# A change to a kernel

A Trainium2 kernel in raw Bass. Each change is traced through the code before it is run; then its result is given, and at the end why.

## The inputs

From the reference program:

~~~python
D_MODEL = 1024
BATCH = 1
SEQ = 512
DEPTH = 2
N_META = 16
MLA_HEADS = 8
Q_LORA = 384
KV_LORA = 256
QK_NOPE = 64
QK_ROPE = 32
V_HEAD = 64
ROPE_THETA = 10000.0
Q_BLOCK = 128
HG_HEADS = 4
HG_KDIM = 128
HG_VDIM = 128
HG_CHUNK = 64
D_FF = 2816
EPS = 1e-6
NEG_BIG = -1e30
F_MIN = 1e-20
MLA_WIDTH = MLA_HEADS * V_HEAD
HG_FWIDTH = HG_HEADS * HG_KDIM
HG_WIDTH = HG_HEADS * HG_VDIM
IN_SPLITS = (Q_LORA, KV_LORA, QK_ROPE, HG_FWIDTH, HG_FWIDTH, HG_WIDTH, HG_WIDTH, D_MODEL, D_MODEL)
D_IN = sum(IN_SPLITS)
DEPTH_2 = 1
SSM_WIDTH = D_MODEL // 2
SSM_GROUP = 16
SSM_GROUPS = SSM_WIDTH // SSM_GROUP
SSM_STATE = 64
N_HEADS = 8
HEAD_DIM = 64
ATTN_WIDTH = N_HEADS * HEAD_DIM
KV_DIM = HEAD_DIM
IDX_HEADS = 4
IDX_DIM = 64
INDEX_TOPK = 256
N_BRANCH = 2
D_FF_2 = -(-8 * D_MODEL // (3 * 256)) * 256
RMS_EPS = 1e-6
DT_MIN = 1e-3
DT_MAX = 1e-1
IN_SIZES = (SSM_WIDTH, ATTN_WIDTH, KV_DIM, KV_DIM, IDX_HEADS * IDX_DIM, IDX_DIM, IDX_HEADS, N_BRANCH * D_MODEL)
def setup_inputs(seed=0):
    out = dict(first_inputs(seed))
    for name, value in second_inputs(seed + 1).items():
        if name != "x":
            out[name + "_2"] = value
    return out
def setup_inputs(seed=0):
    import zlib
    import numpy as np
    out = dict(_drawn_inputs(seed))
    spreads = {}
    factors = {'ffn1_norm': 3.308,
     'mix_norm': 3.058,
     'q_norm': 8.0,
     'kv_norm': 8.0,
     'hg_lb_raw': 2.827,
     'hg_norm': 4.759,
     'ffn2_norm': 3.972,
     'norm1_g_2': 4.723,
     'A_re_2': 64.0,
     'A_im_2': 36.392,
     'log_dt_2': 36.976,
     'B_re_2': 51.296,
     'B_im_2': 51.168,
     'C_re_2': 51.352,
     'C_im_2': 51.816,
     'b_glu_2': 44.317,
     'q_norm_g_2': 8.0,
     'k_norm_g_2': 8.0,
     'idx_k_norm_g_2': 7.672,
     'norm2_g_2': 3.569}
    for name, (base, spread) in spreads.items():
        noise = np.random.default_rng([zlib.crc32(name.encode()), seed]).standard_normal(out[name].shape)
        drawn = base * np.exp(spread * noise) if base else spread * noise
        out[name] = __import__('jax').numpy.asarray(drawn.astype(out[name].dtype))
    for name, factor in factors.items():
        out[name] = (out[name] * factor).astype(out[name].dtype)
    return out
~~~

## The kernel

This version passes the check below. Parts that the changes do not touch are left out, as marked.

~~~python
from contextlib import ExitStack
import numpy as np
import concourse.bass as bass
from concourse import mybir
F32 = mybir.dt.float32
F32R = mybir.dt.float32r
I32 = mybir.dt.int32
ALU = mybir.AluOpType
ACT = mybir.ActivationFunctionType
AX = mybir.AxisListType.X
P = 128
D = 1024
KD = D // P
N_META, SEQ = 16, 512
T1 = N_META + SEQ
DEPTH = 2
EPS = 1e-6
HEADS = 8
NOPE, ROPE, VHEAD = 64, 32, 64
QLORA, KVLORA = 384, 256
KQ, KKV = QLORA // P, KVLORA // P
QK = NOPE + ROPE
HG = 4
# ... lines 24 to 26 left out
GRP, STATE, PCH = 32, 64, 16
CH = 8
NCH = SEQ // CH
# ... lines 30 to 34 left out
U_C = U_F1 + FFN_UNITS
U_UQ = U_C + KQ + KKV + 1
# ... lines 37 to 55 left out
LEVELS = 5 + 4 * 8
# ... lines 57 to 59 left out
TT1 = [(0, 16)] + [(16 + 128 * i, 128) for i in range(4)]
TT2 = [(128 * i, 128) for i in range(4)]
C_ID, C_CAUSAL, C_ROT, C_SWAP, C_BD, C_ONES = (128 * i for i in range(6))
# ... lines 63 to 72 left out
V_D, V_BG, V_QG, V_KG, V_IG = 92, 96, 100, 101, 102
NVEC = 104
# ... lines 75 to 82 left out
        self.eng, self.sem, self.base, self.count = eng, sem, 0, 0
# ... lines 84 to 87 left out
def build(nc, a, out):
    with ExitStack() as ctx:
# ... lines 90 to 105 left out
        ah = at("ah", [P, KD, T1], F32R)
        al = at("al", [P, KD, T1], F32R)
# ... lines 108 to 112 left out
        tmp = at("tmp", [P, 6 * T1])
        rstd = at("rstd", [P, T1])
        con = at("con", [P, NCONST])
        vec = at("vec", [P, NVEC])
# ... lines 117 to 135 left out
        R = at("R", [P, 13120])
# ... lines 137 to 140 left out
        ident, causal, rotm, swap, bd64, ones = (cc(o) for o in (C_ID, C_CAUSAL, C_ROT, C_SWAP, C_BD, C_ONES))
# ... lines 142 to 144 left out
        aux45 = ctx.enter_context(nc.psum_tensor("aux45", [P, 2, 512], F32))
        aux67 = ctx.enter_context(nc.psum_tensor("aux67", [P, 2, 512], F32))
        bank = [aux45[:, 0, :], aux45[:, 1, :], aux67[:, 0, :], aux67[:, 1, :]]
        raw_loaded = [ctx.enter_context(nc.semaphore(f"raw_loaded{i}")) for i in range(SPL)]
        h_in = [ctx.enter_context(nc.semaphore(f"h_in{m}")) for m in range(KD)]
# ... lines 150 to 156 stand in the diff
                  "y_done y_sb y_out y_in gl_in gl_act gl_sig gl_hi gl_ready "
                  "n2_sq n2_ss n2_rms n2_inv n2_done f_var pool_step coef_ok rel_done is_done rel_used negm_ok stored").split()}
        uscr = nc.dram_tensor("u_scratch", [SEQ, CH, NCH], F32, kind="Internal").ap()
        yscr = nc.dram_tensor("y_scratch", [SEQ, CH, NCH], F32, kind="Internal").ap()
# ... lines 161 to 165 left out
        def apart(eng):
            eng.sem_inc(S["apart"], 1)
# ... lines 168 to 173 left out
        GS, US, A32, SG, SQ, SQA = range(6)
        SQ2 = (SQ, GS)
        HSQ, HRMS = (SQ, SQA), (GS, SG)
# ... lines 177 to 179 left out
        qT = R[0:QK, 0:4224].rearrange("p (h t) -> p h t", h=HEADS)
        kT = R[0:QK, 4224:8448].rearrange("p (h t) -> p h t", h=HEADS)
        ckr = R[:, 4224:4224 + 5 * T1].rearrange("p (j t) -> p j t", j=5)
        vtok = R[:, 8448:11008].rearrange("p (c v) -> p c v", c=5)
# ... lines 184 to 186 left out
        vT = tmp[:, 0:4 * T1].rearrange("p (j t) -> p j t", j=4)
        vtok2 = R[:, 0:2560].rearrange("p (c v) -> p c v", c=5)
        attnT = R[:, 2560:3072].rearrange("p (h t) -> p h t", h=HG)
# ... lines 190 to 196 left out
        uT = R[:, 0:2048].rearrange("p (j t) -> p j t", j=4)
        q2 = R[:, 2048:4096].rearrange("p (j t) -> p j t", j=4)
        kk2 = R[:, 4096:4608]
        vtk = R[:, 4608:5120].rearrange("p (c v) -> p c v", c=4)
        vw = R[:, 5120:5632]
# ... lines 202 to 207 left out
        WW = [W, spare[:, 0:1024].rearrange("p (g k c) -> p g k c", g=8, k=CH)]
        EE = [E, R[:, 5120:6272].rearrange("p (g k c) -> p g k c", g=8, k=CH + 1)]
        bt = spare[:, 1024:2080]
        WT = R[:, 9344:10368].rearrange("p (g r) -> p g r", g=8)
# ... lines 212 to 220 left out
        yT = R[:, 7168:9216].rearrange("p (j t) -> p j t", j=4)
        glu = [R[:, 9216 + 512 * i:9728 + 512 * i] for i in range(3)]
        z_out = tmp[:, 2624:3136]
        relb = [ybuf, z_out]
        negq = [negr[:, 64 * i * (i + 1):64 * (i + 1) * (i + 2)] for i in range(4)]
        negm = [negt[:, 64 * i * (i + 1):64 * (i + 1) * (i + 2)] for i in range(4)]
        gates1 = gat[:, :].rearrange("p (m t) -> p m t", t=T1)
        gates2 = gat[:, 0:2 * KD * SEQ].rearrange("p (m t) -> p m t", t=SEQ)
# ... lines 229 to 241 stand in the diff
                self.sem = {}
                for s in "s_done max_done p_done pt_done pt_copied pv_done osb_ok".split():
# ... lines 244 to 257 left out
        def mask1(i, c0, c1):
            st, sz = TT1[i]
# ... lines 260 to 354 left out
            def tables(b):
                for tab, na, nb, xr, xi, kn in ((WW[b % 2], 0, 1, Dr, Di, CH), (EE[b % 2], 2, 3, Cr, Ci, CH + 1)):
                    for g0, n in ((0, 8),) if kn == CH else ((0, 4), (4, 4)):
                        sh = [P, n, kn, PCH]
                        gs = slice(8 * b + g0, 8 * b + g0 + n)
                        part, t = tab[:, g0:g0 + n], bt[:, 0:n * kn * PCH].rearrange("p (g k c) -> p g k c", g=n, k=kn)
                        pstep(nc.gpsimd.tensor_tensor(t, PT[:, nb, gs, 0:kn].unsqueeze(3).broadcast_to(sh),
                                                      xi[:, gs, :].unsqueeze(2).broadcast_to(sh), ALU.mult))
                        pstep(nc.gpsimd.tensor_tensor(part, PT[:, na, gs, 0:kn].unsqueeze(3).broadcast_to(sh),
                                                      xr[:, gs, :].unsqueeze(2).broadcast_to(sh), ALU.mult))
                        add = nc.gpsimd.tensor_tensor(part, part, t, ALU.add)
                        if g0 + n == 8:
                            add.then_inc(S["tab_ok"], 1)
                            tabs[0] += 1
                            pool.wait_ge(S["tab_ok"], tabs[0])
                        else:
                            pstep(add)
                        yield
# ... lines 373 to 396 left out
        def _(pe):
# ... lines 398 to 413 left out
            def norm_sum(t, T, pa=aux45):
                pe.wait_ge(S["x_ready"], t)
                for h in range(2):
                    mm = nc.tensor.matmul(pa[:, h, 0:T // 2], ones, tm(SQA)[:, h * (T // 2):(h + 1) * (T // 2)],
# ... lines 418 to 449 left out
            def attention(A, base, lhs_q, rhs_k, v_of, mask_of, between=None):
                tt, sm = A.tt, A.sem
                ctr = {"r": 0}
                def scores(n):
                    i, h = divmod(n, HEADS)
                    st, sz = tt[i]
                    K = st + sz
# ... lines 457 to 463 left out
                    for b, c0, c1 in parts:
                        mm = nc.tensor.matmul(b[0:sz, 0:c1 - c0], lhs_q(h, st, sz), rhs_k(h, c0, c1), start=True, stop=mask_of(i, c0, c1)[2] is None)
                        m0, m1, msk = mask_of(i, c0, c1)
                        if msk is not None:
                            mm = nc.tensor.matmul(b[0:sz, m0:m1], identr[:, :] if sz == P else ident[0:sz, 0:sz], msk, start=False, stop=True)
# ... lines 469 to 475 left out
                def turn(n):
                    i, h = divmod(n, HEADS)
                    st, sz = tt[i]
                    pe.wait_ge(sm["p_done"], base * A.n + n + 1)
                    apart(pe)
                    for step, chunks in A.rounds:
# ... lines 482 to 484 left out
                        for x, c in enumerate(chunks):
                            ks, kn = tt[c]
                            mm = nc.tensor.transpose(bank[2][0:kn, x * 128:x * 128 + sz], pbuf[n % 2][0:sz, ks:ks + kn], ident[0:sz, 0:sz])
                        mm.then_inc(sm["pt_done"], 1)
                def values(n):
                    i, h = divmod(n, HEADS)
                    st, sz = tt[i]
# ... lines 492 to 496 left out
                    for x in range(i + 1):
                        ks, kn = tt[x]
                        mm = nc.tensor.matmul(bank[3][0:sz, h * 64:h * 64 + 64], ptbuf[n % 2][0:kn, x, 0:sz], v_of(x, kn, h),
                                              start=(x == 0), stop=(x == i))
                    mm.then_inc(sm["pv_done"], 1)
                def turn_out(i):
                    st, sz = tt[i]
                    pe.wait_ge(sm["osb_ok"], base * len(tt) + i + 1)
                    round_free()
                    for j in range(4):
                        mm = nc.tensor.transpose(bank[2][:, j * 128:j * 128 + sz], osb[0:sz, j * 128:(j + 1) * 128], ident[0:sz, 0:sz])
                    mm.then_inc(sm["pt_done"], 1)
                scores(0)
                for n in range(A.n):
# ... lines 511 to 515 left out
                    if n >= 1:
                        values(n - 1)
                    if n >= 2 and (n - 2) % HEADS == HEADS - 1:
# ... lines 519 to 530 stand in the diff
            with pe.Fori(0, DEPTH) as l:
                xb = KD + l * TILES
                ffn(l, U_F1, l * 2, l * TILES, T1, xb)
# ... lines 534 to 541 left out
                for j in range(4):
                    gemm(l, U_UQ + j, KQ, (ah, al), th, ready=(lambda kk: (S["x_ready"], xb + KD + kk + 1)) if j == 0 else None)
                def rotate(u, pa=aux45, src=SG):
                    pe.wait_ge(S["evacuated"], U(l, u) + 1 + PAIRS)
                    for h in range(2):
                        mm = nc.tensor.matmul(pa[:, h, 0:th], rotm, tm(src)[:, h * th:(h + 1) * th], start=True, stop=True)
                    mm.then_inc(S["rot_done"], 1)
# ... lines 549 to 576 stand in the diff
                            if m == 0:
                                lt, rt, n = HK[:, h, st:st + sz], HQ[:, h, st:st + sz], sz
                            else:
# ... lines 580 to 586 stand in the diff
                    if i >= 1:
                        pe.wait_ge(S["s_ready"], l * 5 + i)
                        pe.wait_ge(S["o_evac"], l * 5 + i)
                    for h in range(HG):
                        mm = nc.tensor.transpose(bank[3][0:sz, h * 128:(h + 1) * 128], kh[:, h, 0:sz], ident)
                    mm.then_inc(S["kht_done"], 1)
                    pe.wait_ge(S["merged_lv"], l * LEVELS + lv)
                    for h in range(HG):
                        mm = nc.tensor.matmul(bank[2][:, h * 128:h * 128 + sz], vtok2[0:sz, i, h * 128:(h + 1) * 128],
                                              attnT[0:sz, h, 0:sz], start=True, stop=(i == 0))
                        if i > 0:
                            mm = nc.tensor.matmul(bank[2][:, h * 128:h * 128 + sz], Sst[:, h, :], qt[:, h, 0:sz],
                                                  start=False, stop=True)
                    mm.then_inc(S["o_done"], 1)
                    pe.wait_ge(S["kht_copied"], l * 5 + i + 1)
                    for h in range(HG):
                        mm = nc.tensor.matmul(bank[3][:, h * 128:(h + 1) * 128], khT[0:sz, h, :],
                                              vtok2[0:sz, i, h * 128:(h + 1) * 128], start=True, stop=True)
                    mm.then_inc(S["ds_done"], 1)
                def hg_sum(h):
# ... lines 607 to 609 left out
                    for x in range(2):
                        mm = nc.tensor.matmul((aux45, aux67)[h % 2][:, x, 0:th], ones, tm(HSQ[h % 2])[:, x * th:(x + 1) * th],
# ... lines 612 to 627 left out
            def norm2(j):
# ... lines 629 to 631 left out
                nc.tensor.matmul(bank[0], bd64, tm(SQ, SEQ), start=True, stop=True).then_inc(S["n2_ss"], 1)
            def index_scores(n):
                i, h = n // 4 + 1, n % 4
                st, sz = TT2[i]
# ... lines 636 to 640 left out
            for j in range(13 + EARLY):
# ... lines 642 to 645 left out
                    norm_sum(x2 + KD, SEQ)
                if 6 <= j < 11:
                    norm2(j - 6)
# ... lines 649 to 668 stand in the diff
                    mm = nc.tensor.matmul(bank[2 + g // 4][0:PCH, (g % 4) * 128:(g % 4 + 1) * 128], WW[b % 2][:, g, 0, :],
                                          EE[b % 2][:, g, 0:CH, :].rearrange("p k c -> p (k c)"), start=True, stop=True)
# ... lines 671 to 677 stand in the diff
                if b == 0:
                    pe.wait_ge(S["u_in"], 16 * CH)
                for g in range(8):
                    nc.tensor.matmul(bank[0][:, g * NCH:(g + 1) * NCH], WT[:, g, :], Uc[:, 8 * b + g, :], start=True, stop=True)
                for g in range(8):
                    nc.tensor.matmul(bank[1][0:64, g * NCH:(g + 1) * NCH], WT[:, g, 64:128], Uc[:, 8 * b + g, :], start=True, stop=True)
                    mm = nc.tensor.matmul(bank[1][64:128, g * NCH:(g + 1) * NCH], WT[:, g, 0:64], Uc[:, 8 * b + g, :], start=True, stop=True)
                mm.then_inc(S["x_done"], 1)
                gate2(EARLY + 2 * b + 1)
# ... lines 687 to 692 stand in the diff
                    nc.tensor.matmul(bank[3][:, g * NCH:(g + 1) * NCH], TO[:, g, :], Uc[:, 8 * b + g, :], start=True, stop=False)
                    mm = nc.tensor.matmul(bank[3][:, g * NCH:(g + 1) * NCH], EE[b % 2][:, g, 1:CH + 1, :].rearrange("p k c -> p (k c)"),
# ... lines 695 to 701 stand in the diff
                if PROJ_AT <= n < PROJ_AT + KD:
                    gemm(None, U_PROJ2 + n - PROJ_AT, 4, (ah[:, 4:8, :], al[:, 4:8, :]), th,
                         ready=(lambda kk: (S["yo_ready"], DEPTH * 8 + kk + 1)) if n == PROJ_AT else None)
            pe.wait_ge(S["y_sb"], 4)
            attention(at2, 0, lambda h, st, sz: q2[64 * (h % 2):64 * (h % 2) + 64, h // 2, st:st + sz],
# ... lines 707 to 712 left out
        def _(act):
            act.dma_start(vec[:, :], a["vectors"]).then_inc(S["params_in"], 16)
# ... lines 715 to 781 left out
            def gates_back(l, ub, T, dst, sets):
# ... lines 783 to 785 left out
                act.dma_start(dst, gscr[:, :, 0:T].rearrange("m p t -> p m t")).then_inc(S["gates_in"], 16)
            def merged(l, ub, T, m0):
                for m in range(KD):
# ... lines 789 to 794 stand in the diff
                    i, h = divmod(n, HEADS)
                    st, sz = tt[i]
                    K = st + sz
                    act.wait_ge(sm["max_done"], base * A.n + n + 1)
                    if n >= 2:
                        act.wait_ge(sm["pt_done"], base * (len(A.rounds) + len(tt)) + rounds_until(A, n - 2))
                    if K > 512:
                        src, dst = aux45[0:sz, :, 0:K // 2], pbuf[n % 2][0:sz, 0:K].rearrange("p (a t) -> p a t", a=2)
                    else:
                        src, dst = bank[n % 2][0:sz, 0:K], pbuf[n % 2][0:sz, 0:K]
# ... lines 805 to 818 left out
            act.wait_ge(S["cur_ok"], 1)
            nc.scalar.activation(lbt[:, 1, :], lbt[:, 1, :], ACT.Exp)
            nc.scalar.activation(lbt[:, 2, :], lbt[:, 2, :], ACT.Exp).then_inc(S["act_step"], 1)
            with act.Fori(0, DEPTH) as l:
                nb = 1 + l * NORMS
                act.wait_ge(S["cur_ok"], l + 2)
                ffn(l, U_F1, l * 2, T1, nb, lambda m: gcur[:, KD + m:KD + m + 1], residual)
                for j in range(KQ + KKV):
                    act.wait_ge(S["evacuated"], U(l, U_C + j) + 1 + PAIRS)
                    prep(ckr[:, j, :], pcur[:, j:j + 1], ah[:, j, :], T1)
                    ahead(l, U_C + j)
                rms(nb + 1, T1, QLORA, rstd_q, aux45, 1, QK ** -0.5)
# ... lines 831 to 836 stand in the diff
                    if n == HG_SILU:
                        act.wait_ge(S["evacuated"], U(l, U_HG + 8) + PAIRS)
# ... lines 839 to 841 left out
                    if n == HG_SIG:
                        act.wait_ge(S["evacuated"], U(l, U_HG + 12) + PAIRS)
                        for j in range(4):
# ... lines 845 to 850 stand in the diff
                    while g < 2 * KD and 2 * g + 3 < lv:
                        gate(l, U_GATE, g, T1, l)
                        g += 1
                    act.wait_ge(S["kht_done"], l * 5 + i + 1)
                    nc.scalar.activation(khT[0:sz, :, :], bank[3][0:sz, :].rearrange("p (h k) -> p h k", h=HG),
                                         ACT.Copy).then_inc(S["kht_copied"], 1)
                    act.wait_ge(S["o_done"], l * 5 + i + 1)
                    nc.scalar.activation(HQ[:, :, st:st + sz], bank[2].rearrange("p (h t) -> p h t", h=HG)[:, :, 0:sz],
                                         ACT.Copy, scale=128 ** -0.5).then_inc(S["o_evac"], 1)
# ... lines 860 to 911 left out
            for j in range(6):
                src = q2[:, j, :] if j < 4 else (kk2 if j == 4 else ki2)
# ... lines 914 to 939 left out
            for n in range(12):
                if n % 4 == 0:
                    gates(4 + n // 4, 5 + n // 4)
                K = 128 * (n // 4 + 2)
# ... lines 944 to 948 left out
            def rows_of_chunk(b):
                act.wait_ge(S["wt_done"], b + 1)
                for x in range(2):
                    ins = nc.scalar.activation(WT[:, 4 * x:4 * x + 4, :], bank[x].rearrange("p (g r) -> p g r", g=4), ACT.Copy)
                ins.then_inc(S["wt_copied"], 1)
            rows_of_chunk(0)
            for b in range(4):
# ... lines 956 to 962 left out
                for k in range(CH):
                    act.dma_start(TO[k * PCH:(k + 1) * PCH, :, (CH - 1 - k) * PCH:CH * PCH], MK[:, :, 0:(k + 1) * PCH]).then_inc(S["toep_in"], 16)
                gates(EARLY + 2 * b, EARLY + 2 * b + 2)
                act.wait_ge(S["y_done"], b + 1)
                if b >= 1:
                    act.wait_ge(S["y_out"], 16 * CH * b)
                nc.scalar.activation(ybuf[:, :], bank[3], ACT.Copy).then_inc(S["y_sb"], 1)
# ... lines 970 to 973 left out
                if b < 3:
                    rows_of_chunk(b + 1)
            for x in range(2):
                act.wait_ge(gate_stored[x], (DEPTH * KD + KD) * 16)
# ... lines 978 to 993 stand in the diff
                    nc.scalar.activation(glu[j % 3], glu[j % 3], ACT.Sigmoid, bias=vec[:, V_BG + j:V_BG + j + 1]).then_inc(S["gl_sig"], 1)
                    ahead(None, U_GLU + j)
                j = n - GLU_AT - 4
                if 0 <= j < 4:
                    act.wait_ge(S["gl_in"], 4 + j + 1)
                    nc.scalar.activation(ah[:, 4 + j, 0:SEQ], glu[j % 3], ACT.Copy).then_inc(S["gl_hi"], 1)
# ... lines 1000 to 1002 left out
            act.wait_ge(at2.sem["pt_copied"], len(at2.rounds) + len(TT2))
            for j in range(4):
                nc.scalar.activation(ah[:, j, 0:SEQ], oT[:, j, 0:SEQ], ACT.Copy).then_inc(S["oth"], 1)
# ... lines 1006 to 1010 left out
        def _(dve):
# ... lines 1012 to 1082 left out
            def attention(A, base, out_to, between=None):
# ... lines 1084 to 1086 left out
                def row_max(n):
                    i, h = divmod(n, HEADS)
                    st, sz = tt[i]
                    K = st + sz
                    dve.wait_ge(sm["s_done"], base * A.n + n + 1)
                    src = aux45[0:sz, :, 0:K // 2] if K > 512 else bank[n % 2][0:sz, 0:K]
                    v.tensor_reduce(nmx[0:sz, n:n + 1], src, mybir.AxisListType.XY if K > 512 else AX, ALU.max, negate=True).then_inc(sm["max_done"], 1)
                def copies(n):
                    i, h = divmod(n, HEADS)
                    st, sz = tt[i]
# ... lines 1097 to 1112 left out
                def normalise(i):
                    st, sz = tt[i]
                    dve.wait_ge(sm["pv_done"], base * A.n + (i + 1) * HEADS)
                    step(v.reciprocal(rinv[0:sz, i % 2, :], rsum[0:sz, i % 2, :]))
                    v.tensor_tensor(osb[0:sz, :].rearrange("p (h d) -> p h d", h=HEADS),
                                    bank[3][0:sz, :].rearrange("p (h d) -> p h d", h=HEADS),
                                    rinv[0:sz, i % 2, :].unsqueeze(2).broadcast_to([sz, HEADS, 64]), ALU.mult).then_inc(sm["osb_ok"], 1)
                def copy_out(i):
                    st, sz = tt[i]
                    ctr["r"] += 1
                    dve.wait_ge(sm["pt_done"], rbase + ctr["r"])
                    v.tensor_copy(out_to[:, :, st:st + sz], bank[2].rearrange("p (j t) -> p j t", j=4)[:, :, 0:sz]).then_inc(sm["pt_copied"], 1)
                    dve.wait_ge(sm["pt_copied"], rbase + ctr["r"])
                row_max(0)
                for n in range(A.n):
# ... lines 1128 to 1132 left out
                    if n >= 1 and (n - 1) % HEADS == HEADS - 1:
                        normalise((n - 1) // HEADS)
                    if n >= 2 and (n - 2) % HEADS == HEADS - 1:
# ... lines 1136 to 1145 stand in the diff
                    dve.wait_ge(S["x_ready"], m)
                prep(m, hT[:, m, :], vec[:, V_GAIN + m:V_GAIN + m + 1], xh[:, m, :], xl[:, m, :], T1, m == 0, SQ2[m % 2])
            inv_rms(0, T1, rstd)
            r0, r1 = (vec[:, V_LAYER + 10 * l + 5:V_LAYER + 10 * l + 9] for l in range(2))
            step(v.tensor_tensor(lbt[:, 0, :], r0, r1, ALU.max))
            v.tensor_tensor(lbt[:, 1, :], r0, lbt[:, 0, :], ALU.subtract)
            v.tensor_tensor(lbt[:, 2, :], r1, lbt[:, 0, :], ALU.subtract).then_inc(S["cur_ok"], 1)
            dve.wait_ge(S["act_step"], 1)
# ... lines 1154 to 1170 left out
            with dve.Fori(0, DEPTH) as l:
# ... lines 1172 to 1176 left out
                v.tensor_copy(gcur[:, 3 * KD:], gnx[:, bass.ds(l, 1), :].rearrange("p l n -> p (l n)")).then_inc(S["cur_ok"], 1)
# ... lines 1178 to 1186 left out
                def rope(n, dsts, pa=aux45, src=SG):
                    dve.wait_ge(S["rot_done"], 3 * l + n + 1)
                    v.tensor_tensor(tm(US), tm(src), con[:, C_COS:C_COS + T1], ALU.mult)
                    step(v.tensor_tensor(halves(tm(A32), th), pa[:, :, 0:th], halves(con[:, C_SIN:C_SIN + T1], th), ALU.mult))
                    for x, dst in enumerate(dsts):
                        ins = v.tensor_tensor(dst, tm(US)[32 * (x % 4):32 * (x % 4) + 32, :], tm(A32)[32 * (x % 4):32 * (x % 4) + 32, :], ALU.add)
                    step(ins)
                evac(l, U_C + 5, tm(SG), rstd[:, :], th)
                inv_rms(nb + 2, T1, rstd_kv)
                for j in range(4):
                    dve.wait_ge(S["gemm_done"], U(l, U_UQ + j) + 1 + SPL)
# ... lines 1198 to 1218 stand in the diff
                        evac(l, U_HG + q, hg_dst[q], rstd[:, :], th)
                    if HG_F <= n < HG_F + 4:
                        j = n - HG_F
                        dve.wait_ge(S["hg_act"], l * 12 + 8 + j + 1)
                        step(v.tensor_scalar(HF[:, j, :], HF[:, j, :], pcur[:, 9 + j:10 + j], pcur[:, 5 + j:6 + j], ALU.mult, ALU.add))
# ... lines 1224 to 1233 stand in the diff
                lv = 0
                for i, (st, sz) in enumerate(TT1):
                    nl = sz.bit_length()
                    def blk(x, m, st=st, sz=sz):
                        return x[:, :, st:st + sz].rearrange("p h (b m) -> p h b m", m=m)
                    def merge(m, n, sz=sz):
                        dve.wait_ge(S["lv_done"], l * LEVELS + n + 1)
                        if n >= 1:
                            dve.wait_ge(S["merged_lv"], l * LEVELS + n)
                        apart(dve)
                        dst = attnT[0:sz, :, 0:sz]
                        msk = mask_i[0:sz, m:m + 1, 0:sz]
                        src = bank[n % 2][0:sz, :].rearrange("p (h t) -> p h t", h=HG)
                        if m == 0:
                            v.copy_predicated(dst, msk.broadcast_to([sz, HG, sz]), src[:, :, 0:sz]).then_inc(S["merged_lv"], 1)
                        else:
                            hm = 1 << (m - 1)
                            nb_ = sz // (2 * hm)
                            v.copy_predicated(dst.rearrange("p h (b m) -> p h b m", m=2 * hm)[:, :, :, hm:],
                                              msk.rearrange("p o (b m) -> p o b m", m=2 * hm)[:, :, :, hm:].broadcast_to([sz, HG, nb_, hm]),
                                              src[:, :, 0:sz // 2].rearrange("p h (b m) -> p h b m", m=hm)).then_inc(S["merged_lv"], 1)
                    if i >= 1:
# ... lines 1256 to 1261 stand in the diff
                        hm = 1 << (m - 1)
                        fb = blk(HF, 2 * hm)
                        sb = blk(suf, 2 * hm, 0)
                        if m >= 3:
                            dve.wait_ge(S["lv_done"], l * LEVELS + lv - 1)
                        v.tensor_tensor(qd[m % 2][:, :, 0:sz // 2].rearrange("p h (b m) -> p h b m", m=hm), blk(HQ, 2 * hm)[:, :, :, hm:], fb[:, :, :, hm:], ALU.mult)
                        v.tensor_tensor(blk(kd[m % 2], 2 * hm, 0)[:, :, :, 0:hm], blk(HK, 2 * hm)[:, :, :, 0:hm], sb[:, :, :, 0:hm],
                                        ALU.mult).then_inc(S["kd_ready"], 1)
                        dve.wait_ge(S["kd_ready"], l * LEVELS + lv + 1)
# ... lines 1271 to 1279 left out
                    v.tensor_tensor(qt[:, :, 0:sz], HQ[:, :, st:st + sz], HF[:, :, st:st + sz], ALU.mult).then_inc(S["kq_ready"], 1)
# ... lines 1281 to 1401 left out
            def index_score(n):
                i, h = n // 4 + 1, n % 4
                K = 128 * (i + 1)
# ... lines 1405 to 1424 left out
            for j in range(13):
                evac(None, U_IN2 + j, dsts[j], rstd2[:, :], th)
                if j < KD:
                    hm = hT[:, j, N_META:T1]
                    v.scalar_tensor_tensor(hm, hm, vec[:, V_GAIN + 48 + j:V_GAIN + 49 + j], rstd1, ALU.mult, ALU.mult)
                if j in (2, 4, 5, 6):
                    next(pieces)
                if 7 <= j < 12:
                    norm2(j - 7)
# ... lines 1434 to 1441 stand in the diff
            for n in range(12):
# ... lines 1443 to 1449 stand in the diff
            gates(7, EARLY)
            pick(3)
            x1t, x2t = tmp[:, 1024:1536], tmp[:, 1536:2048]
            m8 = tmp[:, 2112:2624]
            cidx = con[:, C_CIDX:C_CIDX + NCH].unsqueeze(1).broadcast_to([P, 8, NCH])
            for b in range(4):
# ... lines 1456 to 1459 left out
                v.scalar_tensor_tensor(tmp[:, 0:512], tmp[:, 512:1024], -1.0, tmp[:, 512:1024], ALU.mult, ALU.max).then_inc(S["s5_pre"], 1)
# ... lines 1461 to 1474 left out
                dve.wait_ge(S["act_step"], 6 + b)
# ... lines 1476 to 1479 left out
                v.tensor_tensor_scan(z_out, m8, x1t, 0.0, ALU.mult, ALU.add).then_inc(S["z_ok"], 1)
# ... lines 1481 to 1484 left out
                step(v.tensor_tensor(x2t, bank[2], tmp[:, 512:1024], ALU.mult))
                if b >= 1:
                    dve.wait_ge(S["y_done"], b)
                v.tensor_tensor(S65[:, :, 1:NCH + 1], x1t.rearrange("p (g c) -> p g c", g=8), x2t.rearrange("p (g c) -> p g c", g=8),
                                ALU.subtract).then_inc(S["st_ok"], 1)
# ... lines 1490 to 1505 stand in the diff
                    v.tensor_tensor(al[:, 4 + j, 0:SEQ], glu[j % 3], ah[:, 4 + j, 0:SEQ].bitcast(F32), ALU.subtract).then_inc(S["yo_ready"], 1)
                j = n - GLU_AT - 1
                if 0 <= j < 4:
                    dve.wait_ge(S["gemm_done"], U(None, U_GLU + j) + 1 + SPL)
                    if j == 3:
                        dve.wait_ge(S["yo_ready"], DEPTH * 8 + 1)
                    v.tensor_copy(halves(glu[j % 3], th), psum_pair(U_GLU + j, th)).then_inc(S["evacuated"], 1)
                j = n - GLU_AT - 3
                if 0 <= j < 4:
                    dve.wait_ge(S["gl_sig"], j + 1)
                    v.tensor_tensor(glu[j % 3], uT[:, j, :], glu[j % 3], ALU.mult).then_inc(S["gl_in"], 1)
                m = n - PROJ_AT - 1
                if 0 <= m < KD:
                    if m == 0:
                        dve.wait_ge(S["gates_in"], DEPTH * 16 + 16)
# ... lines 1521 to 1546 left out
    for lv in range(8):
# ... lines 1548 to 1604 left out
~~~

## The check

Each version is built for the chip and then run in the instruction-level simulator with its race detector on. The run must end, and the outputs must be finite and agree with the reference within bounds. A version can fail by a data race, a semaphore race, a deadlock, NaN or inf, wrong values, a read of memory that it has not written, or a refusal by the build. The simulator fills memory that was never written with NaN and refuses most reads of bytes that still belong to an earlier tile. The race detector takes semaphore waits and drains, with what follows from them, as order. Queue order serves between TensorE's matmuls and transposes, except in the row-tile case below; on another engine it does not order a compute instruction's write after an earlier compute instruction's read, whatever the distance. It also counts as data races, when nothing orders them, two engines on one PSUM bank and 32-partition quadrant, reads included; two matmuls from different row tiles of one tiling mode into one bank and quadrant; and two Pool instructions in which different Q7 cores both read or both write the same 16 partitions, the cores being counted from each operand's start partition. A wait on an engine's compute instruction covers its earlier compute instructions. Most reads of SBUF or PSUM bytes last written under another tensor's name are refused, padding included.

## Change 1, to the kernel above

~~~diff
--- before.py
+++ after.py
@@ -150,7 +150,7 @@
         gate_stored = [ctx.enter_context(nc.semaphore(f"gate_stored{i}")) for i in range(2)]
         S = {n: ctx.enter_context(nc.semaphore(n)) for n in ("apart s5v_in gate_sig gates_in split_hi split_done gemm_done evacuated norm_act x_ready ss_done rms_done rstd_ok "
                   "silu_done a_done ahi_done a_ready sig_done m_done mhi_done m_ready consts_in params_in "
-                  "dve_step act_step cur_ok rot_done vt_done vt_copied "
+                  "dve_step act_step cur_ok rot_done kpe_ready kpe_copied vt_done vt_copied "
                   "hg_act s5_pre kd_ready lv_done merged_lv kq_ready kht_done kht_copied ds_done s_ready o_done o_evac "
                   "hgsq hgss hgrms yb_in ybhi yo_ready oth "
                   "u_perm u_out u_in s5_par tab_ok wt_done wt_copied mk_done mk_copied toep_in x_done z_ok zs_done st_ok "
@@ -229,13 +229,12 @@
         hgv = [gst[:, 0, :], gst[:, 1, :], negt[:, 0:T1], negt[:, T1:2 * T1]]
         HG_SILU, HG_SIG, HG_F = 23, 33, 35
         EARLY = 8
-        SKIP_AT, GLU_AT, PROJ_AT = 7, 9, 17
+        SKIP_AT, GLU_AT, PROJ_AT = 5, 11, 19
         def hg_units(n):
             return range(n * 16 // at1.n, (n + 1) * 16 // at1.n)
         pbuf = [tmp[:, i * T1:(i + 1) * T1] for i in range(2)]
         ptbuf = [tmp[:, 2 * T1 + i * 640:2 * T1 + (i + 1) * 640].rearrange("p (c t) -> p c t", c=5) for i in range(2)]
         osb = tmp[:, 2336:2848]
-        tiles_of = {0: TT1, 1: TT2}
         class Attn:
             def __init__(self, tt, name):
                 self.tt, self.n = tt, len(tt) * HEADS
@@ -519,12 +518,12 @@
                         turn_out((n - 2) // HEADS)
                 values(A.n - 1)
                 turn_out(len(tt) - 1)
-            def v_turns(src, count, nfeat, base):
-                for i, (st, sz) in enumerate(tiles_of[count]):
+            def v_turns(src, base):
+                for i, (st, sz) in enumerate(TT1):
                     r = base + i
                     if i >= 2:
                         pe.wait_ge(S["vt_copied"], r - 1)
-                    for j in range(nfeat):
+                    for j in range(4):
                         mm = nc.tensor.transpose(bank[2 + i % 2][0:sz, j * 128:(j + 1) * 128], src(j, st, sz), ident)
                     mm.then_inc(S["vt_done"], 1)
             pe.wait_ge(S["consts_in"], 16)
@@ -549,28 +548,31 @@
                 rotate(U_C + 5)
                 gemm(l, U_UQ + 4, KQ, (ah, al), th)
                 gemm(l, U_UQ + 5, KQ, (ah, al), th)
-                rotate(U_UQ + 4, aux45, GS)
                 for j in range(8):
                     if j == 1:
+                        rotate(U_UQ + 4, aux45, GS)
+                    if j == 2:
                         rotate(U_UQ + 5, aux67)
                     gemm(l, U_UKV + j, KKV, (ah[:, KQ:KQ + KKV, :], al[:, KQ:KQ + KKV, :]), th,
                          ready=(lambda kk: (S["x_ready"], xb + KD + KQ + kk + 1)) if j == 0 else None)
                 pe.wait_ge(S["evacuated"], U(l, U_HG) + PAIRS)
-                v_turns(lambda j, st, sz: vT[:, j, st:st + sz], 0, 4, l * 10)
+                v_turns(lambda j, st, sz: vT[:, j, st:st + sz], l * 10)
                 def hg_inputs(n):
                     for q in hg_units(n):
                         gemm(l, U_HG + q, KD, (xh, xl), th)
+                pe.wait_ge(S["kpe_copied"], l + 1)
                 pe.wait_ge(S["vt_copied"], l * 10 + 5)
                 attention(at1, l, lambda h, st, sz: qT[:, h, st:st + sz], lambda h, c0, c1: kT[:, h, c0:c1],
                           lambda x, kn, h: vtok[0:kn, x, h * 64:h * 64 + 64], mask1, hg_inputs)
                 pe.wait_ge(S["evacuated"], U(l, U_GATE) + PAIRS)
                 pe.wait_ge(at1.sem["pt_copied"], (l + 1) * (len(at1.rounds) + len(TT1)))
-                v_turns(lambda j, st, sz: hgv[j][:, st:st + sz], 0, 4, l * 10 + 5)
+                v_turns(lambda j, st, sz: hgv[j][:, st:st + sz], l * 10 + 5)
                 lv = 0
                 for i, (st, sz) in enumerate(TT1):
                     nl = sz.bit_length()
                     for m in range(nl):
-                        pe.wait_ge(S["kd_ready"], l * LEVELS + lv + 1)
+                        if m or i == 0:
+                            pe.wait_ge(S["kd_ready"], l * LEVELS + lv + 1)
                         if lv >= 2:
                             pe.wait_ge(S["merged_lv"], l * LEVELS + lv - 1)
                         for h in range(HG):
@@ -580,7 +582,7 @@
                                 lt, rt, n = kd[m % 2][:, h, 0:sz], qd[m % 2][:, h, 0:sz // 2], sz // 2
                             mm = nc.tensor.matmul(bank[lv % 2][0:sz, h * 128:h * 128 + n], lt, rt, start=True, stop=True)
                         mm.then_inc(S["lv_done"], 1)
-                        if lv % 2 == 1 and lv // 2 < 2 * KD:
+                        if lv == 0 or lv >= 3 and lv % 2 == 1 and lv // 2 < 2 * KD:
                             gemm(l, U_GATE + lv // 2, KD, (xh, xl), th)
                         lv += 1
                     pe.wait_ge(S["kq_ready"], l * 5 + i + 1)
@@ -649,20 +651,23 @@
                 if j == 14:
                     norm2(5)
                 if j == 15:
-                    v_turns(lambda j, st, sz: vw[:, st:st + sz], 1, 1, DEPTH * 10)
+                    for i, (st, sz) in enumerate(TT2):
+                        mm = nc.tensor.transpose(bank[3][:, i * P:(i + 1) * P], vw[:, st:st + sz], ident)
+                    mm.then_inc(S["vt_done"], 1)
                 if j == 18:
                     pe.wait_ge(S["n2_done"], 6)
                 if 18 <= j < 21:
                     for x in range(4):
                         index_scores(4 * (j - 18) + x)
             pe.wait_ge(S["rel_done"], 12)
-            pe.wait_ge(S["vt_copied"], DEPTH * 10 + 4)
-            def tables(b):
+            pe.wait_ge(S["vt_copied"], DEPTH * 10 + 1)
+            def rows_of_chunk(b):
                 pe.wait_ge(S["tab_ok"], 2 * b + 2)
                 for g in range(8):
                     mm = nc.tensor.transpose(bank[g // 4][:, (g % 4) * 128:(g % 4 + 1) * 128],
                                              WW[b % 2][:, g, :, :].rearrange("p k c -> p (k c)"), ident)
                 mm.then_inc(S["wt_done"], 1)
+            def responses(b):
                 if b >= 1:
                     pe.wait_ge(S["y_sb"], b)
                 for g in range(8):
@@ -671,7 +676,8 @@
                 mm.then_inc(S["mk_done"], 1)
             def gate2(g):
                 gemm(None, U_GATE2 + g, KD, (xh, xl), th, t0=N_META)
-            tables(0)
+            rows_of_chunk(0)
+            responses(0)
             for b in range(4):
                 gate2(EARLY + 2 * b)
                 pe.wait_ge(S["wt_copied"], b + 1)
@@ -687,6 +693,8 @@
                 pe.wait_ge(S["mk_copied"], b + 1)
                 pe.wait_ge(S["z_ok"], b + 1)
                 nc.tensor.matmul(bank[2], swap, z_out, start=True, stop=True).then_inc(S["zs_done"], 1)
+                if b < 3:
+                    rows_of_chunk(b + 1)
                 pe.wait_ge(S["st_ok"], b + 1)
                 pe.wait_ge(S["toep_in"], 16 * CH * (b + 1))
                 for g in range(8):
@@ -695,7 +703,7 @@
                                           S65[:, g, 0:NCH], start=False, stop=True)
                 mm.then_inc(S["y_done"], 1)
                 if b < 3:
-                    tables(b + 1)
+                    responses(b + 1)
             def s5_out(n):
                 if GLU_AT <= n < GLU_AT + 4:
                     gemm(None, U_GLU + n - GLU_AT, 4, (ah, al), th, ready=(lambda kk: (S["gl_ready"], kk + 1)) if n == GLU_AT else None)
@@ -789,6 +797,10 @@
                     act.wait_ge(S["m_done"], m0 + m + 1)
                     nc.scalar.activation(mh[:, m, 0:T], tm(MB[m % 2], T), ACT.Copy).then_inc(S["mhi_done"], 1)
                     ahead(l, ub + m)
+            def v_copies(dst, base):
+                for i, (st, sz) in enumerate(TT1):
+                    act.wait_ge(S["vt_done"], base + i + 1)
+                    nc.scalar.activation(dst[0:sz, i, :], bank[2 + i % 2][0:sz, :], ACT.Copy).then_inc(S["vt_copied"], 1)
             def attention(A, base, between=None):
                 tt, sm = A.tt, A.sem
                 for n in range(A.n):
@@ -831,6 +843,10 @@
                 rms(nb + 2, T1, KVLORA, rstd_kv, aux67)
                 for j in range(1 + 6 + 8):
                     ahead(l, U_C + 5 + j)
+                    if j == 7:
+                        act.wait_ge(S["kpe_ready"], l + 1)
+                        nc.scalar.activation(kT[64:96, HEADS // 2:, :], kT[64:96, 0:HEADS // 2, :], ACT.Copy).then_inc(S["kpe_copied"], 1)
+                v_copies(vtok, l * 10)
                 def hg_inputs(n):
                     for q in hg_units(n):
                         ahead(l, U_HG + q)
@@ -845,6 +861,7 @@
                             nc.scalar.activation(HK[:, j, :], HF[:, j, :], ACT.Sigmoid, scale=-1.0)
                             nc.scalar.activation(HF[:, j, :], HF[:, j, :], ACT.Sigmoid).then_inc(S["hg_act"], 1)
                 attention(at1, l, hg_inputs)
+                v_copies(vtok2, l * 10 + 5)
                 lv = g = 0
                 for i, (st, sz) in enumerate(TT1):
                     lv += sz.bit_length()
@@ -978,16 +995,16 @@
             act.wait_ge(S["gemm_done"], U(None, U_GLU) + SPL)
             act.dma_start(gates2, gscr[:, :, 0:SEQ].rearrange("m p t -> p m t")).then_inc(S["gates_in"], 16)
             def s5_out(n):
-                if n == 2:
+                if n == 3:
                     act.wait_ge(S["y_out"], 16 * CH * 4)
                     for j in range(4):
                         act.dma_start(yT[:, j, :], yscr[j * P:(j + 1) * P].rearrange("f j c -> f (j c)")).then_inc(S["y_in"], 16)
-                if n == SKIP_AT:
-                    for j in range(4):
-                        act.wait_ge(S["gl_in"], j + 1)
-                        nc.scalar.activation(uT[:, j, :], uT[:, j, :], ACT.Gelu_apprx_tanh).then_inc(S["gl_act"], 1)
-                        act.wait_ge(S["gl_act"], 2 * j + 1)
-                        nc.scalar.activation(ah[:, j, 0:SEQ], uT[:, j, :], ACT.Copy).then_inc(S["gl_act"], 1)
+                j = n - SKIP_AT - 1
+                if 0 <= j < 4:
+                    act.wait_ge(S["gl_in"], j + 1)
+                    nc.scalar.activation(uT[:, j, :], uT[:, j, :], ACT.Gelu_apprx_tanh).then_inc(S["gl_act"], 1)
+                    act.wait_ge(S["gl_act"], 2 * j + 1)
+                    nc.scalar.activation(ah[:, j, 0:SEQ], uT[:, j, :], ACT.Copy).then_inc(S["gl_act"], 1)
                 j = n - GLU_AT - 2
                 if 0 <= j < 4:
                     act.wait_ge(S["evacuated"], U(None, U_GLU + j) + 1 + PAIRS)
@@ -1136,10 +1153,6 @@
                         copy_out((n - 2) // HEADS)
                 normalise(len(tt) - 1)
                 copy_out(len(tt) - 1)
-            def v_copies(dst, count, nfeat, base):
-                for i, (st, sz) in enumerate(tiles_of[count]):
-                    dve.wait_ge(S["vt_done"], base + i + 1)
-                    v.tensor_copy(dst[0:sz, i, 0:nfeat * 128], bank[2 + i % 2][0:sz, 0:nfeat * 128]).then_inc(S["vt_copied"], 1)
             dve.wait_ge(S["params_in"], 16)
             for m in range(KD):
                 if m >= 1:
@@ -1198,21 +1211,21 @@
                     v.tensor_tensor(halves(qT[0:64, 2 * j, :], th), psum_pair(U_UQ + j, th)[0:64], halves(rstd_q[0:64, :], th), ALU.mult)
                     v.tensor_tensor(halves(qT[0:64, 2 * j + 1, :], th), psum_pair(U_UQ + j, th)[64:128], halves(rstd_q[64:128, :], th),
                                     ALU.mult).then_inc(S["evacuated"], 1)
-                rope(0, [kT[64:96, h, :] for h in range(HEADS)])
+                rope(0, [kT[64:96, h, :] for h in range(HEADS // 2)])
+                dve.sem_inc(S["kpe_ready"], 1)
                 evac(l, U_UQ + 4, tm(GS), rstd_q, th)
                 evac(l, U_UQ + 5, tm(SG), rstd_q, th)
-                rope(1, [qT[64:96, x, :] for x in range(4)], aux45, GS)
                 for j in range(4):
                     dve.wait_ge(S["gemm_done"], U(l, U_UKV + j) + 1 + SPL)
                     v.tensor_tensor(halves(kT[0:64, 2 * j, :], th), psum_pair(U_UKV + j, th)[0:64], halves(rstd_kv[0:64, :], th), ALU.mult)
                     v.tensor_tensor(halves(kT[0:64, 2 * j + 1, :], th), psum_pair(U_UKV + j, th)[64:128], halves(rstd_kv[64:128, :], th),
                                     ALU.mult).then_inc(S["evacuated"], 1)
                     if j == 0:
+                        rope(1, [qT[64:96, x, :] for x in range(4)], aux45, GS)
+                    if j == 1:
                         rope(2, [qT[64:96, 4 + x, :] for x in range(4)], aux67)
                 for j in range(4):
                     evac(l, U_UKV + 4 + j, vT[:, j, :], rstd_kv, th)
-                v_copies(vtok, 0, 4, l * 10)
-                dve.wait_ge(S["vt_copied"], l * 10 + 5)
                 hg_dst = [x[:, j, :] for x in (HQ, HGT, HF) for j in range(4)] + hgv
                 def hg_inputs(n):
                     for q in hg_units(n):
@@ -1224,10 +1237,6 @@
                         v.tensor_scalar(HF[:, j, :], HF[:, j, :], 1e-20, None, ALU.max)
                         step(v.tensor_scalar(HK[:, j, :], HK[:, j, :], pcur[:, 9 + j:10 + j], None, ALU.mult))
                 attention(at1, l, oT, hg_inputs)
-                v_copies(vtok2, 0, 4, l * 10 + 5)
-                dve.wait_ge(S["vt_copied"], l * 10 + 10)
-                v.memset(attnT[:, :, :], 0.0)
-                step(v.memset(tmp[:, 0:2048], 0.0))
                 def due(lv):
                     if lv >= 3 and lv % 2 == 1 and lv // 2 - 1 < 2 * KD:
                         gate(l, U_GATE, lv // 2 - 1, T1, l, rstd[:, :])
@@ -1256,6 +1265,9 @@
                         dve.wait_ge(S["o_done"], l * 5 + i)
                     v.memset(suf[:, :, 0:sz], 1.0).then_inc(S["kd_ready"], 1)
                     dve.wait_ge(S["kd_ready"], l * LEVELS + lv + 1)
+                    if i == 0:
+                        v.memset(attnT[:, :, :], 0.0)
+                        step(v.memset(tmp[:, 0:2048], 0.0))
                     due(lv)
                     lv += 1
                     for m in range(1, nl):
@@ -1434,8 +1446,9 @@
             gates(0, 2)
             norm2(5)
             next(pieces)
-            v_copies(vtk, 1, 1, DEPTH * 10)
-            dve.wait_ge(S["vt_copied"], DEPTH * 10 + 4)
+            dve.wait_ge(S["vt_done"], DEPTH * 10 + 1)
+            v.tensor_copy(vtk[:, :, :], bank[3].rearrange("p (c v) -> p c v", c=len(TT2))).then_inc(S["vt_copied"], 1)
+            dve.wait_ge(S["vt_copied"], DEPTH * 10 + 1)
             gates(2, 4)
             next(pieces)
             v.tensor_copy(negq[0], causal).then_inc(S["negm_ok"], 1)
@@ -1443,7 +1456,7 @@
                 if n % 4 == 0:
                     gates(4 + n // 4, 5 + n // 4)
                 index_score(n)
-                if n == 1:
+                if n == 3:
                     next(pieces, None)
                 if n >= 4 and n % 2 == 1:
                     pick(1)
@@ -1490,16 +1503,17 @@
                 dve.wait_ge(S["st_ok"], b + 1)
             def s5_out(n):
                 pick(1)
-                if n == SKIP_AT:
-                    dve.wait_ge(S["y_in"], 64)
-                    for j in range(4):
-                        uv = uT[:, j, :].rearrange("p (c j) -> p j c", j=CH)
-                        v.scalar_tensor_tensor(uv, uv, vec[:, V_D + j:V_D + j + 1], yT[:, j, :].rearrange("p (j c) -> p j c", j=CH),
-                                               ALU.mult, ALU.add).then_inc(S["gl_in"], 1)
-                if n == SKIP_AT + 1:
-                    for j in range(4):
-                        dve.wait_ge(S["gl_act"], 2 * j + 2)
-                        v.tensor_tensor(al[:, j, 0:SEQ], uT[:, j, :], ah[:, j, 0:SEQ].bitcast(F32), ALU.subtract).then_inc(S["gl_ready"], 1)
+                j = n - SKIP_AT
+                if 0 <= j < 4:
+                    if j == 0:
+                        dve.wait_ge(S["y_in"], 64)
+                    uv = uT[:, j, :].rearrange("p (c j) -> p j c", j=CH)
+                    v.scalar_tensor_tensor(uv, uv, vec[:, V_D + j:V_D + j + 1], yT[:, j, :].rearrange("p (j c) -> p j c", j=CH),
+                                           ALU.mult, ALU.add).then_inc(S["gl_in"], 1)
+                j = n - SKIP_AT - 2
+                if 0 <= j < 4:
+                    dve.wait_ge(S["gl_act"], 2 * j + 2)
+                    v.tensor_tensor(al[:, j, 0:SEQ], uT[:, j, :], ah[:, j, 0:SEQ].bitcast(F32), ALU.subtract).then_inc(S["gl_ready"], 1)
                 j = n - GLU_AT - 4
                 if 0 <= j < 4:
                     dve.wait_ge(S["gl_hi"], j + 1)
~~~

### Trace

1. Hunks in order.
   - The semaphore list gains `kpe_ready` and `kpe_copied`.
   - `SKIP_AT, GLU_AT, PROJ_AT` become 5, 11, 19, and `tiles_of` goes.
   - PE `v_turns` is fixed to TT1 and four features, on banks 2 and 3.
   - `rotate(U_UQ + 4)` moves to j == 1 and `rotate(U_UQ + 5)` to j == 2. A PE wait on `kpe_copied` is added.
   - The PE level loop drops the `kd_ready` wait at m == 0 for i ≥ 1, and gate gemm 0 moves from lv 1 to lv 0.
   - The four `vw` transposes go to bank 3 with one `vt_done`.
   - `tables` splits into `rows_of_chunk` (banks 0, 1) and `responses` (banks 2, 3).
   - ACT gains `v_copies` (vtok, vtok2) and the kT copy for heads 4 to 7.
   - ACT and DVE `s5_out` spread the skip work over several n.
   - DVE loses `v_copies` and its two `vt_copied` waits. rope(0) writes four heads, rope(1) moves after UKV 0 and rope(2) after UKV 1. The attnT and tmp memsets move behind the suf memset.
   - DVE makes one vtk copy, and `next(pieces, None)` moves to n == 3.

2. Is the kT copy ordered? rope(0) ends in `step(ins)`, then `dve.sem_inc(S["kpe_ready"], 1)`. The step's helper is left out; it is used everywhere as issue-and-wait. ACT waits `kpe_ready` at l+1, reads heads 0 to 3 on partitions 64 to 95 and writes heads 4 to 7. Head 4 (R columns 6336 to 6863) lies over ckr j = 4. That was read for the splits, which the later rms chain covers before rope(0). PE waits `kpe_copied` at l+1 ahead of scores. Partition start 64 with 32 partitions is legal, and so is an ACT copy within SBUF.

3. Rotations. PE issues UQ4, UQ5, UKV0, rotate 1, UKV1, rotate 2. DVE runs evac UQ4, evac UQ5, UKV0, rope(1), UKV1, rope(2). rope(1) waits `rot_done` 3l+2, which rotate 1 gives after UKV0; no cycle arises. aux45 was last read by rope(0), before evac UQ4, on which rotate 1 waits. GS, US, A32 and SG lie under vT, whose evacs follow both ropes. This closes.

4. vtok on ACT. PE waits `evacuated` up to U_HG, then transposes. ACT waits `vt_done` 10l+i+1 and copies bank 2+i%2. PE at i = 2, 3, 4 waits `vt_copied` 10l+1, +2, +3, each releasing the bank about to be overwritten. Then `pe.wait_ge(S["vt_copied"], l * 10 + 5)` stands before attention, so banks 2 and 3 are free when turn and values write them. DVE no longer waits, but its first work waits on s_done, behind that PE wait. Closed.

5. vtok2 on ACT: does the same protection exist? With base 10l+5, PE at i = 4 waits `vt_copied` 10l+8, so copies 0, 1, 2 are complete. Copy 3 reads bank 3 and copy 4 reads bank 2; neither is waited on by PE. Formerly DVE made these copies and waited `vt_copied` l*10+10 before the suf memset that raises `kd_ready`, so PE's `kd_ready` wait covered them. DVE's wait is removed, and no PE wait for 10l+10 replaces it.

6. Following PE on tile 0: levels 0 to 4 write banks 0 and 1, with gate gemms at lv 0 and 3. Then come `kq_ready`, the `if i >= 1` block skipped, and
   `nc.tensor.transpose(bank[3][0:sz, h * 128:(h + 1) * 128], kh[:, h, 0:sz], ident)`.
   This writes bank 3, quadrant 0, which ACT's copy 3 reads over partitions 0 to 127. The o matmul then writes bank 2, which copy 4 reads, behind only `merged_lv`. The first ACT semaphore on this printed path is `kht_copied`, after both writes.

7. Is there an indirect order? `kq_ready`, `kd_ready` and `merged_lv` are DVE increments, and DVE's printed work after attention has no ACT wait. The gate gemms use weights split through `ahead`; U_GATE and U_GATE+1 may be split before ACT reaches `v_copies`. DVE's `gate` in `due(3)` might wait on a later ACT split. The bodies of gemm, ahead and gate are left out, so such an edge cannot be claimed. The Trainium skill's PSUM page says two engines on one bank and quadrant at once are a collision, to be guarded by semaphore. The printed lines carry no guard.

8. vtok2 data for PE: tile 0 uses chunk 0, covered by `vt_copied` 10l+8. Chunks 3 and 4 are read after `kht_copied`, an ACT increment behind all five copies. Only the banks are exposed.

9. Skipped `kd_ready` at m = 0, i = 1 (lv 5): operands HK and HQ at new columns were finished before tile 0's `kd_ready`. Bank 1 is released by `merged_lv` 4, and PE has already waited for 5. ACT's HQ write is to the previous tile's columns. The next level waits count lv+1, still consistent. Closed.

10. Moved memsets: PE at i = 0, m = 0 needs only HK and HQ, and `step` completes both before any merge or kd write. attnT and tmp were last used by attention, whose final `pt_done` DVE waited for. Whether suf lies in tmp[0:2048] is on a left-out line. Gate gemms: lv 0 gives unit 0 and lv 3 gives unit 1, so none is lost or doubled.

11. vtk: four [128,128] transposes fill bank 3 exactly. DVE waits `vt_done` 21, copies, and waits `vt_copied` 21; PE's wait is also 21. Both layers reach 20. Counts agree.

12. rows_of_chunk(b+1) writes banks 0 and 1 after `z_ok` b+1, so DVE's reads leading to z_out are over. It needs `tab_ok` 2b+4. The tables use the other WW and EE slot, last read by chunk b−1; the Pool loop's own waits are left out. ACT copies WT after `y_done` b+1, past PE's reads of WT.

13. Skip path: y_in DMA at n = 3, DVE skip at n = 5 to 8, gelu at 6 to 9, gl_ready at 7 to 10, GLU at 11. `yo_ready` is made at 15 to 18, before PROJ at 19. `gl_act` waits 2j+1 and 2j+2 match two increments per j. PROJ ends at 26 and its DVE side at 27, under 32.

14. Weighing: every other change closes on printed waits or rests on left-out lines. The fault met first is tile 0's PE write to bank 3 (then bank 2) against ACT's last two vtok2 copies, in layer 0. Only an unseen ACT-to-DVE or ACT-to-PE edge in the gate units could order them. The forecast is a PSUM data race, with real doubt on that account.

Verdict before the run: it fails with a data race (chance of passing: 42 in 100).

### Result

The version failed with a data race.

~~~text
PsumBankConflict: PSUM bank conflict (core 0): PE WRITE(aux67) and the earlier Activation READ(aux67) both use PSUM bank 7, partitions 0-31, and nothing orders them: the earlier instruction is Activation instruction #276 and engine PE is only synchronized with Activation instructions through #275.
Prior Instruction I-16112 : ACT Activation wait:S[vt_done]>=R[Activation_tmp_16109] out=[dt.float32@R_84_set+1536:[[13120, 128], [1, 512]]] in=[dt.float32@aux67_set+512:[[1024, 128], [1, 512]], 0, 1, 0] func=ActivationFunctionType.Copy  update:S[vt_copied]++1
Current Instruction I-7370 :  PE Matmult wait:S[kq_ready]>=R[PE_tmp_5890] out=[dt.float32@aux67_set+512:[[1024, 16], [1, 128]]] in=[dt.float32@con_65_set:[[2931, 128], [1, 128]], dt.float32@R_84_set+3584:[[13120, 128], [1, 16]]] start_tensor_calc=True stop_tensor_calc=True is_transpose=True tile_size=(128, 32) tile_position=(0, 0) 
~~~

## Trying a fix

Steps 5 and 6 found it: Activation #276 is `vtok2` copy 3 (output at R+1536), and PE's wait reached only #275, copy 2. I-7370 is tile 0's `kh` transpose into bank 7. One PE wait for `vt_copied` l*10+10 must precede it and cover bank 2's copy 4 as well.

~~~diff
--- before.py
+++ after.py
@@ -586,4 +586,6 @@
                             gemm(l, U_GATE + lv // 2, KD, (xh, xl), th)
                         lv += 1
+                    if i == 0:
+                        pe.wait_ge(S["vt_copied"], l * 10 + 10)
                     pe.wait_ge(S["kq_ready"], l * 5 + i + 1)
                     if i >= 1:
~~~

The wait reaches ACT's fifth `vtok2` copy before PE writes bank 3 or bank 2. ACT makes those copies after `vt_done` alone, so no cycle arises; the counts are 10 and 20 for the two layers, and the later DVE increment to 21 is then ordered too. The remaining risk is a second fault hidden until now: the moved `tmp` memset, the skipped `kd_ready` wait, or the new order in the chunk loop and `s5_out`. Chance of passing: 85 in 100.

The patched version passed the check.

The pass confirms that PE's missing wait for the last two `vtok2` copies was the fault, and that no hidden second one stops the check; the patched version was not run on a chip. The patch cures the fault and leaves the copies on ACT. It gives up only the overlap of tile 0's `kh` transposes with copy 4, which matters first to the o matmul. By the printed lines, a wait for l*10+9 before the transposes and one for l*10+10 before the o matmul would order both pairs and keep that overlap; this form was not run.

## Why change 1 failed

The deciding rule is one bank and quadrant, two engines, no order; it comes from the check and from the PSUM page of the Trainium skill. That page says the chip does not arbitrate: overlap raises an error and colliding reads return wrong data. Whether this pair overlaps in time on a chip was not run. Before the change, DVE waited for all five of its own copies ahead of raising `kd_ready`.

The trace in hindsight. The forecast was right and by the true cause. Step 5 decided it, with the uncovered copies and the removed DVE wait, and step 6 named the pair that was reported.

Recounted, and holding: 10l+5+4−1 = 10l+8; head 4 at 4224+4·528 = 6336; vt_done 21; PROJ at 19 to 26 with its DVE side at 20 to 27.

Step 7 left open an edge through the unprinted gate helpers; the message settles that none reaches PE before this write. The bank 2 pair of step 6 is not named by the message, and the patched version's wait covers it. Steps 2, 10 and 12 rested partly on left-out lines (the step helper, suf's place, the Pool waits); the patched version passed with those parts of the change in it.

To carry over. When PSUM evacuation moves to another engine, list which waits of the old engine carried order to TensorE's next write of those banks, and check that the last copies, not only those that free a buffer inside the loop, are still waited for.
